# A change to a kernel

A Trainium2 kernel in raw Bass. Each change is traced through the code before it is run; then its result is given, and at the end why.

## The inputs

From the reference program:

~~~python
D_MODEL = 1024
BATCH = 1
SEQ = 256
DEPTH = 2
N_HEADS = 8
HEAD_DIM = D_MODEL // N_HEADS
ROT_DIM = HEAD_DIM // 4
ROPE_THETA = 500000.0
D_FF = ((8 * D_MODEL // 3 + 255) // 256) * 256
MOBA_BLOCK = 256
MOBA_TOPK = 3
MOBA_Q_CHUNK = 64
SB_Q_BLOCK = 128
N_A_LAYERS = DEPTH // 2
N_B_LAYERS = DEPTH - N_A_LAYERS
DEEPNORM_ALPHA = (2.0 * DEPTH) ** 0.25
DEEPNORM_BETA = (8.0 * DEPTH) ** -0.25
LN_EPS = 1e-5
N_SUB = 3
NEG_INF = -1e30
kernel_name = 'yoco_moba_stickbreak_macaron_deepnorm_adaln'
_drawn_inputs = setup_inputs
def setup_inputs(seed: int = 0) -> dict:
    key = jax.random.key(seed)
    ks = jax.random.split(key, 14)
    d, f = D_MODEL, D_FF
    nrm = jax.random.normal
    return {
        'x': nrm(ks[0], (BATCH, SEQ, d), jnp.float32),
        'c': nrm(ks[1], (BATCH, d), jnp.float32),
        'w_ada': nrm(ks[2], (DEPTH, d, 3 * N_SUB * d), jnp.float32) * (0.1 * d ** -0.5),
        'b_ada': nrm(ks[3], (DEPTH, 3 * N_SUB * d), jnp.float32) * 0.01,
        'ln_g': 1.0 + 0.02 * nrm(ks[4], (DEPTH, N_SUB, d), jnp.float32),
        'ln_b': 0.02 * nrm(ks[5], (DEPTH, N_SUB, d), jnp.float32),
        'w_ffn_in': nrm(ks[6], (DEPTH, 2, d, 2 * f), jnp.float32) * d ** -0.5,
        'w_ffn_out': nrm(ks[7], (DEPTH, 2, f, d), jnp.float32) * (f ** -0.5 * DEEPNORM_BETA),
        'w_qkv_a': nrm(ks[8], (N_A_LAYERS, d, 3 * d), jnp.float32) * d ** -0.5,
        'w_q_b': nrm(ks[9], (N_B_LAYERS, d, d), jnp.float32) * d ** -0.5,
        'w_kv_ada': nrm(ks[10], (d, 2 * d), jnp.float32) * (0.1 * d ** -0.5),
        'b_kv_ada': nrm(ks[11], (2 * d,), jnp.float32) * 0.01,
        'w_kv_b': nrm(ks[12], (d, 2 * d), jnp.float32) * d ** -0.5,
        'w_o': nrm(ks[13], (DEPTH, d, d), jnp.float32) * (d ** -0.5 * DEEPNORM_BETA),
    }
def setup_inputs(seed=0):
    import zlib
    import numpy as np
    out = dict(_drawn_inputs(seed))
    spreads = {}
    factors = {'b_ada': 8.0, 'b_kv_ada': 8.0}
    for name, (base, spread) in spreads.items():
        noise = np.random.default_rng([zlib.crc32(name.encode()), seed]).standard_normal(out[name].shape)
        drawn = base * np.exp(spread * noise) if base else spread * noise
        out[name] = __import__('jax').numpy.asarray(drawn.astype(out[name].dtype))
    for name, factor in factors.items():
        out[name] = (out[name] * factor).astype(out[name].dtype)
    return out
~~~

## The kernel

This version passes the check below. Parts that the changes do not touch are left out, as marked.

~~~python
import math
from contextlib import ExitStack
import numpy as np
import concourse.bass as bass
from concourse import mybir
F32 = mybir.dt.float32
F32R = mybir.dt.float32r
BF16 = mybir.dt.bfloat16
ACT = mybir.ActivationFunctionType
ALU = mybir.AluOpType
AX = mybir.AxisListType
P = 128
D = 1024
SEQ = 256
KT = D // P
TT = SEQ // P
HEADS = 8
DH = D // HEADS
# ... lines 19 to 26 left out
CH = 2048
RAW = 6
# ... lines 29 to 31 left out
FFN_CHUNKS = 3 * STEPS
N_FFN = [0] * 4
N_FFN[0] = 0
N_QKV = N_FFN[0] + FFN_CHUNKS
N_WO = [N_QKV + 12, 0]
N_FFN[1] = N_WO[0] + 4
N_KV = N_FFN[1] + FFN_CHUNKS
N_FFN[2] = N_KV + 8
N_Q = N_FFN[2] + FFN_CHUNKS
N_WO[1] = N_Q + 4
N_FFN[3] = N_WO[1] + 4
N_ALL = N_FFN[3] + FFN_CHUNKS
KV = 2
ORDER = [(0, 0), (0, 1), (0, 3), (0, 4), (0, 6), (0, 7), (0, 2), (0, 5),
# ... lines 46 to 48 left out
BIAS_AT = [{0: 0, KV: MODS, 1: MODS + 2}[layer] + j for layer, j in ORDER]
def unit(layer, j):
    return ORDER.index((layer, j))
# ... lines 52 to 58 left out
GATE_OF = [unit(0, 2), unit(0, 5), unit(0, 8), unit(1, 2), unit(1, 5), unit(1, 8)]
def kept(u):
    return sum(v not in GATE_OF for v in range(u + 1))
FIRST_UNIT = [unit(0, 3), unit(KV, 0), unit(1, 3), None]
GATE_W = [0.5, 1.0, 0.5, 0.5, 1.0, 0.5]
C_ID, C_TRI, C_CAUSAL, C_STRICT, C_KEEP, C_COS, C_SIN, C_ROT = (
# ... lines 65 to 67 left out
LAST_CHUNK = [N_FFN[0] + FFN_CHUNKS - 1, N_WO[0] + 3, N_FFN[1] + FFN_CHUNKS - 1,
              N_FFN[2] + FFN_CHUNKS - 1, N_WO[1] + 3, N_FFN[3] + FFN_CHUNKS - 1]
H_OF_FFN = [0, 2, 4, 6]
def build(nc, x, c, w_ada, b_ada, ln_g, ln_b, w_ffn_in, w_ffn_out, w_qkv_a, w_q_b,
          w_kv_ada, b_kv_ada, w_kv_b, w_o, consts, out):
    ctx = ExitStack()
    with ctx:
        def sb(name, shape, dt=F32):
            return ctx.enter_context(nc.sbuf_tensor(name, shape, dt))
        def sem(name):
            return ctx.enter_context(nc.semaphore(name))
# ... lines 79 to 84 left out
        x_sb = sb("x_sb", [P, TT, D])
# ... lines 86 to 94 left out
        qT = sb("qT", [P, HEADS, SEQ])
        kT = sb("kT", [P, HEADS, SEQ])
        v_sb = sb("v_sb", [P, TT, D])
# ... lines 98 to 101 left out
        cond = sb("cond", [P, 8])
        total = sb("total", [P, TT + 1])
        nmean = sb("nmean", [P, TT])
        sq = sb("sq", [P, TT])
        sd = sb("sd", [P, TT])
        rstd = sb("rstd", [P, TT])
        neg_ones = sb("neg_ones", [P, P])
        zeros = sb("zeros", [P, 512], BF16)
        masks = sb("masks", [P, 3, P], BF16)
        eps_t = sb("eps_t", [P, 1])
        mx = sb("mx", [P, HEADS, 2])
        nmx = sb("nmx", [P, HEADS, 2])
        rs = sb("rs", [P, HEADS, 2])
        rinv = sb("rinv", [P, HEADS, 2])
# ... lines 116 to 118 left out
        ident = cst[:, C_ID:C_ID + P]
        tri = cst[:, C_TRI:C_TRI + P]
        causal = cst[:, C_CAUSAL:C_CAUSAL + P]
        strict = cst[:, C_STRICT:C_STRICT + P]
        keep = cst[:, C_KEEP:C_KEEP + P]
        ident_b, causal_b, strict_b = (masks[:, i, :] for i in range(3))
# ... lines 125 to 132 left out
        z = qT[:, :, :].rearrange("p (t h) s -> p t (h s)", t=TT)
        h_fulls = [h_full[:, :, :], tmp[:, 0:1024].rearrange("p (k t) -> p k t", k=KT)]
        psum = ctx.enter_context(nc.psum_tensor("psum", [P, 8, 512], F32))
        gu = [psum[:, 0, :], psum[:, 1, :]]
# ... lines 137 to 139 left out
        y_tok = [psum[:, 4 + 2 * t:6 + 2 * t, :].rearrange("p b n -> p (b n)") for t in range(TT)]
# ... lines 141 to 144 left out
        w_used = sem("w_used")
# ... lines 146 to 151 left out
        masks_ready = sem("masks_ready")
        cst_in = sem("cst_in")
        x_in = sem("x_in")
        c_in = sem("c_in")
# ... lines 156 to 161 left out
        turned = sem("turned")
        h_act = sem("h_act")
        h_dve = sem("h_dve")
        h_hi_ready = sem("h_hi_ready")
        h_lo_ready = sem("h_lo_ready")
        coef_ready = sem("coef_ready")
        silu_ready = sem("silu_ready")
        a_ready = sem("a_ready")
# ... lines 170 to 175 stand in the diff
        sq_ready = sem("sq_ready")
        sd_ready = sem("sd_ready")
        xn_ready = sem("xn_ready")
        x_ready = sem("x_ready")
        out_done = sem("out_done")
        proj_kept = sem("proj_kept")
        rot_ready = sem("rot_ready")
        rope_done = sem("rope_done")
# ... lines 184 to 188 left out
        probT_kept = sem("probT_kept")
# ... lines 190 to 214 left out
        PROJ = ([(N_QKV + i, w_qkv_a[0], 256 * i) for i in range(12)],
                [(N_KV + i, w_kv_b, 256 * i) for i in range(8)],
                [(N_Q + i, w_q_b[0], 256 * i) for i in range(4)])
        @block.sync
        def _(sp):
            def load(n, halves, at=None):
                if at is not None or n >= RAW:
                    sp.wait_ge(w_lo_ready, n - RAW + 1 if at is None else at + (n - RAW + 1))
                else:
                    sp.wait_ge(acc_steps, 2 * n + 2)
                for half, src in enumerate(halves):
                    dst = raw[:, n % RAW, half * (CH // 2):(half + 1) * (CH // 2)]
                    sp.dma_start(dst.rearrange("p (k n) -> p k n", n=src.shape[2]), src).then_inc(raw_in[n % RAW], 16)
# ... lines 228 to 232 left out
            def load_ffn(f):
                w_in, w_out, n = w_ffn_in[f // 2, f % 2], w_ffn_out[f // 2, f % 2], N_FFN[f]
                load(n, inner_chunk(w_in, 0))
                load(n + 1, inner_chunk(w_in, P))
                peeled = 2 if f == 0 else 0
                for s in range(1, 1 + peeled):
                    load_step(w_in, w_out, n, s)
                with sp.Fori(0, (STEPS - 1 - peeled) // 2) as b:
                    for s in (1 + peeled, 2 + peeled):
                        load_step(w_in, w_out, n, s, b)
                load(n + FFN_CHUNKS - 1, rows_chunk(w_out, DFF - 256))
# ... lines 244 to 249 stand in the diff
                                                     1024 * (m // 4):1024 * (m // 4 + 1)]).then_inc(landed, 16)
                if m == 3:
                    sp.dma_start(cst[:, 0:P], consts[:, 0:P]).then_inc(cst_in, 16)
            for t in range(TT):
                sp.dma_start(x_sb[:, t, :], x[0, t * P:(t + 1) * P, :]).then_inc(x_in, 16)
            load_ffn(0)
            sp.dma_start(cst[:, P:], consts[:, P:]).then_inc(cst_in, 16)
            for n, w, at in PROJ[0]:
# ... lines 258 to 267 left out
            for t in range(TT):
                sp.wait_ge(x_ready, 2 * 5 + t + 1)
                sp.dma_start(out[0, t * P:(t + 1) * P, :], x_sb[:, t, :]).then_inc(out_done, 16)
            sp.wait_ge(out_done, 32)
        @block.gpsimd
        def _(pool):
            def load_unit(u):
                layer, j = ORDER[u]
                w, b = (w_kv_ada, b_kv_ada) if layer == KV else (w_ada[layer], b_ada[layer])
                if u in GATE_OF:
                    g = GATE_OF.index(u)
                    if g:
                        pool.wait_ge(acc_steps, 8 * GATE_OF[g - 1] + 1)
# ... lines 281 to 292 left out
        def _(act):
            def split_hi(n, at=0, turn=0):
                act.wait_ge(raw_in[n % RAW], 32 * (n // RAW + 1) + 16 + 32 * turn)
                if n >= SPL:
                    act.wait_ge(w_used, n + at - SPL + 1)
                nc.scalar.activation(w_hi[:, n % SPL, :], raw[:, n % RAW, :], ACT.Copy).then_inc(w_hi_ready, 1)
            def silu(f, n, s, t, at=0):
                act.wait_ge(w_used, (n + 3 * s - 1 if s else n) + t + 1 + at)
                nc.scalar.activation(silu_t[:, t, :], gu[t][:, 0:SEQ], ACT.Silu).then_inc(silu_ready, 1)
            def inner_hi(f, s, t, turn=0):
                act.wait_ge(a_ready, 2 * STEPS * f + 2 * s + t + 1 + 4 * turn)
                nc.scalar.activation(a_hi[:, s % 2, t, :], a_full[:, t, :], ACT.Copy).then_inc(a_hi_ready, 1)
            def ffn_step(f, n, s, at=0, turn=0):
                for t in range(2):
                    silu(f, n, s, t, at)
                    split_hi(n + 3 * s + 2 + t, at, turn)
                    inner_hi(f, s, t, turn)
                split_hi(n + 3 * s + 4, at, turn)
            def ffn(f):
                first_unit = FIRST_UNIT[f]
                n = N_FFN[f]
# ... lines 314 to 316 left out
                        ffn_step(f, n, s, at=6 * b, turn=b)
                    if first_unit is not None:
                        keep_unit(b + first_unit)
                load_ln_rows(NORM_OF_FFN[f])
                ffn_step(f, n, STEPS - 2)
                s = STEPS - 1
                silu(f, n, s, 0)
                inner_hi(f, s, 0)
# ... lines 325 to 333 stand in the diff
                nc.scalar.activation(modT[:, bass.ds(u, 1), :], misc[0][:, 0:KT].unsqueeze(1), ACT.Copy,
                                     scale=-1.0)\
                  .then_inc(mod_ready, 1)
            def load_ln_rows(i):
                if i:
                    act.wait_ge(x_ready, 2 * i)
                act.dma_start(g_row[:, :], ln_g[i // 3, i % 3, :].partition_broadcast(P)).then_inc(ln_row_in, 16)
                act.dma_start(b_row[:, :], ln_b[i // 3, i % 3, :].partition_broadcast(P)).then_inc(ln_row_in, 16)
            def keep_gate(i):
                act.wait_ge(unit_out, GATE_OF[i] + 1)
                nc.scalar.activation(gate[:, :], misc2, ACT.Copy, scale=-GATE_W[i], bias=GATE_W[i])\
                  .then_inc(gate_ready, 1)
            def h_modulate(i, t):
                act.wait_ge(turned, 4 * i + 2 * t + 1)
                act.wait_ge(coef_ready, i + 1)
                for k in range(KT // 2):
                    last = nc.scalar.activation(h_fulls[t][:, k, :], tr_bank[t][0][:, k * P:(k + 1) * P], ACT.Identity,
                                                scale=coef[:, i, 0, k:k + 1], bias=coef[:, i, 1, k:k + 1])
                last.then_inc(h_act, 1)
            def h_hi(i, t):
                act.wait_ge(h_act, 2 * i + t + 1)
                nc.scalar.activation(hT_hi[:, 0:4, t * P:(t + 1) * P], h_fulls[t][:, 0:4, :], ACT.Copy)\
                  .then_inc(h_hi_ready, 1)
                act.wait_ge(h_dve, 2 * i + t + 1)
                nc.scalar.activation(hT_hi[:, 4:8, t * P:(t + 1) * P], h_fulls[t][:, 4:8, :], ACT.Copy)\
                  .then_inc(h_hi_ready, 1)
            def deviation(i, t):
                act.wait_ge(mean_ready, 2 * i + t + 1)
                nc.scalar.activation(y_tok[t], z[:, t, :], ACT.Square, bias=nmean[:, t:t + 1],
                                     accum_out=sq[:, t:t + 1]).then_inc(sq_ready, 1)
                act.wait_ge(sq_ready, 2 * i + t + 1)
                nc.scalar.activation(sd[:, t:t + 1], sq[:, t:t + 1], ACT.Sqrt, scale=1.0 / D, bias=eps_t[:, 0:1])\
# ... lines 366 to 380 stand in the diff
            for block_, row, b, first, rows in ((0, 0, b_ada[0], 0, 72), (0, 72, b_kv_ada, 0, 8),
                                                (1, 0, b_kv_ada, 8, 8), (1, 8, b_ada[1], 0, 72)):
                act.dma_start(tmp[row:row + rows, (2 + block_) * P:(3 + block_) * P],
                              b.rearrange("(k p) -> k p", p=P)[first:first + rows, :]).then_inc(rows_in, 16)
            act.wait_ge(c_in, 16)
            nc.scalar.activation(cond[:, :], cond[:, :], ACT.Silu).then_inc(cond_ready, 1)
            act.wait_ge(rows_turned, 1)
# ... lines 388 to 404 stand in the diff
                if i == 0:
                    act.wait_ge(x_ready, 2)
# ... lines 407 to 412 stand in the diff
                    act.wait_ge(probT_ready, h - 1)
                nc.scalar.activation(prob[:, h % 2, 0:P], y[h % 2][:, 0:P], ACT.Exp, scale=SCALE,
                                     bias=nmx[:, h, 0:1], accum_out=rs[:, h, 0:1])
                nc.scalar.activation(prob[:, h % 2, P:384], y[h % 2][:, P:384], ACT.Exp, scale=SCALE,
                                     bias=nmx[:, h, 1:2], accum_out=rs[:, h, 1:2]).then_inc(exp_done, 1)
            def keep_probT(h):
                act.wait_ge(probT_ready, h + 1)
                nc.scalar.activation(qT[:, h, :], y[2 + h % 2][:, 0:SEQ], ACT.Copy)
# ... lines 421 to 431 stand in the diff
            for h in range(4):
                keep_yT(0, h)
            keep_gate(1)
            split_hi(N_WO[0] + 2)
            keep_yT(0, 4)
            keep_yT(0, 5)
            split_hi(N_WO[0] + 3)
            keep_yT(0, 6)
            keep_yT(0, 7)
            split_hi(N_WO[0] + 4)
            norm(1, 2, LAST_CHUNK[1])
            nc.scalar.preload_act_table(ACT.Silu)
            ffn(1)
            norm(2, 3, LAST_CHUNK[2])
            n = N_KV
            for i in range(8):
                split_hi(n + i + 2)
# ... lines 449 to 454 stand in the diff
                                         ACT.Copy).then_inc(proj_kept, 1)
                else:
# ... lines 457 to 464 stand in the diff
            nc.scalar.preload_act_table_set("natural_log_exp_and_others")
            n = N_Q
            def stick_logs(h):
                act.wait_ge(z_ready, h + 1)
                if h >= 2:
                    act.wait_ge(pv_ready, HEADS + h - 1)
                nc.scalar.activation(prob[:, h % 2, :], y[h % 4][:, 0:384], ACT.Abs).then_inc(abs_done, 1)
# ... lines 472 to 477 left out
                nc.scalar.activation(prob[:, h % 2, :], y[h % 4][:, 0:384], ACT.Exp).then_inc(weight_ready, 1)
            for i in range(4):
                split_hi(n + i + 2)
                act.wait_ge(w_used, n + i + 1)
                if i == 0:
                    act.wait_ge(x_ready, 2 * 3 + 2)
                nc.scalar.activation(qT[:, 2 * i:2 * i + 2, :], gu[i % 2].rearrange("p (h t) -> p h t", h=2),
# ... lines 485 to 491 stand in the diff
                if 1 <= h <= HEADS:
                    stick_weights(h - 1)
                if h >= 2:
                    keep_yT(1, h - 2)
# ... lines 496 to 501 stand in the diff
            deviation(5, 0)
            deviation(5, 1)
        @block.vector
        def _(dve):
            steps = [0]
            def own(instruction):
                steps[0] += 1
                instruction.then_inc(dve_step, 1)
                dve.wait_ge(dve_step, steps[0])
            def split_lo(n, at=0):
                dve.wait_ge(w_hi_ready, n + at + 1)
                nc.vector.tensor_tensor(w_lo[:, n % SPL, :], raw[:, n % RAW, :], w_hi[:, n % SPL, :].bitcast(F32),
                                        ALU.subtract).then_inc(w_lo_ready, 1)
            def accumulate(u, q, gate_i=None):
                sums = acc[:, :]
                if isinstance(u, int) and u < STAGED // 4:
                    src, landed = staged(4 * u + q)
                    dve.wait_ge(landed, 16)
                    if u == 0:
                        sums = acc0
                else:
                    src = ada[:, q % 2, :, :]
                    dve.wait_ge(ada_in[q % 2], 32 * u + (16 * (q // 2) + 16 - 8 * STAGED))
                    if q == 0:
                        dve.wait_ge(unit_out, u)
                for r in range(2):
                    factor = cond[:, 2 * q + r:2 * q + r + 1]
                    if q == 0 and r == 0:
                        if gate_i is None:
                            nc.vector.tensor_scalar(sums, src[:, r, :], factor, None, ALU.mult).then_inc(acc_steps, 1)
                            continue
                        dve.wait_ge(bias_in, 16 * gate_i + 16)
                        base = bias0[:, :]
                    else:
                        dve.wait_ge(acc_steps, 8 * u + 2 * q + r)
                        base = sums
                    nc.vector.scalar_tensor_tensor(out=sums, in0=src[:, r, :], scalar=factor, in1=base,
                                                   op0=ALU.mult, op1=ALU.add).then_inc(acc_steps, 1)
# ... lines 540 to 556 left out
            def inner(f, s, t, turn=0):
                dve.wait_ge(silu_ready, 2 * STEPS * f + 2 * s + t + 1 + 4 * turn)
                nc.vector.tensor_tensor(a_full[:, t, :], gu[t][:, SEQ:2 * SEQ], silu_t[:, t, :], ALU.mult)\
                  .then_inc(a_ready, 1)
# ... lines 561 to 564 left out
            def ffn_step(f, n, s, at=0, turn=0, u=None, parts=((), (), ()), gate_i=None):
                for t in range(2):
                    inner(f, s, t, turn)
                    for q in parts[t]:
                        accumulate(u, q, gate_i)
                    split_lo(n + 3 * s + 2 + t, at)
                    inner_lo(f, s, t, turn)
                for q in parts[2]:
                    accumulate(u, q, gate_i)
                split_lo(n + 3 * s + 4, at)
            def ffn(f, operands):
                n, i, first_unit = N_FFN[f], NORM_OF_FFN[f], FIRST_UNIT[f]
                ffn_step(f, n, 0)
                if f in (1, 3):
                    for t in range(TT):
# ... lines 580 to 583 left out
                            ffn_step(f, n, s, at=6 * b, turn=b)
                    else:
                        u = b + first_unit
                        ffn_step(f, n, 1, at=6 * b, turn=b, u=u, parts=((0,), (1,), ()))
                        ffn_step(f, n, 2, at=6 * b, turn=b, u=u, parts=((2,), (3,), ()))
                ffn_step(f, n, STEPS - 2, u=GATE_OF[i], parts=((0, 1), (2,), (3,)), gate_i=i)
                s = STEPS - 1
                inner(f, s, 0)
# ... lines 592 to 599 stand in the diff
            def h_modulate(i, t):
                dve.wait_ge(turned, 4 * i + 2 * t + 2)
                dve.wait_ge(coef_ready, i + 1)
                for k in range(KT // 2, KT):
                    last = nc.vector.tensor_scalar(h_fulls[t][:, k, :], tr_bank[t][1][:, (k - 4) * P:(k - 3) * P],
                                                   coef[:, i, 0, k:k + 1], coef[:, i, 1, k:k + 1], ALU.mult, ALU.add)
                last.then_inc(h_dve, 1)
            def h_lo(i, t):
# ... lines 608 to 626 left out
            def residual_second(i):
                dve.wait_ge(w_used, LAST_CHUNK[i] + 1)
# ... lines 629 to 643 left out
            def norm(i, h, last_chunk):
# ... lines 645 to 647 left out
                h_modulate(h, 0)
                normalise(i, 1)
                h_lo(h, 0)
                h_modulate(h, 1)
                h_lo(h, 1)
                split_lo(last_chunk + 2)
# ... lines 654 to 666 left out
            def keep_yT(layer, h):
                dve.wait_ge(yT_hi_ready, HEADS * layer + h + 1)
                nc.vector.tensor_tensor(hT_lo[:, h, :], gu[h % 2][:, 0:SEQ], hT_hi[:, h, :].bitcast(F32),
                                        ALU.subtract).then_inc(yT_lo_ready, 1)
            nc.vector.memset(eps_t[:, :], EPS)
            nc.vector.memset(neg_ones[:, :], -1.0)
            nc.vector.memset(zeros[:, :], 0.0)
            nc.vector.memset(bias0[:, :], 0.0).then_inc(set_up, 1)
            dve.wait_ge(cond_ready, 1)
            for u in range(2):
                for q in range(4):
                    accumulate(u, q)
            dve.wait_ge(rows_ready, 1)
# ... lines 680 to 688 stand in the diff
            n = N_QKV
            def rope(i):
                side = (qT, kT)[i // 4][0:ROT, 2 * (i % 4):2 * (i % 4) + 2, :]
                two = [ROT, 2, SEQ]
                dve.wait_ge(rot_ready, i + 1)
                if i:
                    dve.wait_ge(rope_done, i)
                own(nc.vector.tensor_tensor(rope_t.rearrange("p (h t) -> p h t", h=2),
                                            misc[i % 2][0:ROT, :].rearrange("p (h t) -> p h t", h=2),
                                            sin_t.unsqueeze(1).to_broadcast(two), ALU.mult))
                own(nc.vector.tensor_tensor(side, side, cos_t.unsqueeze(1).to_broadcast(two), ALU.mult))
                nc.vector.tensor_tensor(side, side, rope_t.rearrange("p (h t) -> p h t", h=2), ALU.add)\
                  .then_inc(rope_done, 1)
            for i in range(8):
                split_lo(n + i + 2)
                if i >= 1:
                    rope(i - 1)
# ... lines 706 to 718 stand in the diff
                own(nc.vector.reduce_max(mx[:, h, 1:2], y[h % 2][:, P:384], AX.X))
                nc.vector.tensor_scalar(nmx[:, h, :], mx[:, h, :], -SCALE, None, ALU.mult).then_inc(nmax_ready, 1)
            def soft_scale(h):
                dve.wait_ge(exp_done, h + 1)
                own(nc.vector.reciprocal(rinv[:, h, :], rs[:, h, :]))
                nc.vector.tensor_scalar(prob[:, h % 2, 0:P], prob[:, h % 2, 0:P], rinv[:, h, 0:1], None, ALU.mult)
                nc.vector.tensor_scalar(prob[:, h % 2, P:384], prob[:, h % 2, P:384], rinv[:, h, 1:2], None,
                                        ALU.mult).then_inc(prob_ready, 1)
            for i in range(4):
# ... lines 728 to 734 stand in the diff
                keep_yT(0, h)
            split_lo(N_WO[0] + 2)
            keep_yT(0, 4)
            keep_yT(0, 5)
            split_lo(N_WO[0] + 3)
            keep_yT(0, 6)
            keep_yT(0, 7)
            split_lo(N_WO[0] + 4)
# ... lines 743 to 745 left out
            for i in range(8):
                split_lo(N_KV + i + 2)
# ... lines 748 to 752 left out
            for t in range(TT):
                h_modulate(4, t)
            for t in range(TT):
                h_lo(4, t)
            ffn(2, (5,))
            norm(3, 5, LAST_CHUNK[3])
            for i in range(4):
                split_lo(N_Q + i + 2)
# ... lines 761 to 767 stand in the diff
                dve.wait_ge(ln1p_done, h + 1)
                own(nc.vector.scalar_tensor_tensor(out=sp_t[:, h % 2, :], in0=y[h % 4][:, 0:384], scalar=0.0,
                                                   in1=prob[:, h % 2, :], op0=ALU.max, op1=ALU.add))
                nc.vector.tensor_tensor(sp_t[:, h % 2, 0:P], sp_t[:, h % 2, 0:P], keep, ALU.mult)
                nc.vector.tensor_tensor(sp_t[:, h % 2, SEQ:384], sp_t[:, h % 2, SEQ:384], keep, ALU.mult)\
                  .then_inc(keepsum_ready, 1)
# ... lines 774 to 779 stand in the diff
                split_lo(N_WO[1] + j + 2)
            norm(4, 6, LAST_CHUNK[4])
            ffn(3, ())
            last_norm(5)
        @block.tensor
        def _(pe):
            def three(dst, stat, mov, start, stop):
                (s_hi, s_lo), (m_hi, m_lo) = stat, mov
                nc.tensor.matmul(dst, s_hi, m_hi, start=start, stop=False)
                nc.tensor.matmul(dst, s_hi, m_lo, start=False, stop=False)
                return nc.tensor.matmul(dst, s_lo, m_hi, start=False, stop=stop)
            def w_cols(n, k, j, inner):
                at, width = (j * 1024 + k * P if inner else k * 256 + j * P), P
# ... lines 793 to 803 left out
            def turn_tile(src, t, ready=None):
                for k in range(KT):
                    if ready and k % 4 == 0:
                        pe.wait_ge(ready[0], ready[1] + k // 4)
                    last = nc.tensor.transpose(tr_bank[t][k // 4][:, (k % 4) * P:(k % 4 + 1) * P],
                                               src[:, t, k * P:(k + 1) * P], ident)
                    if k % 4 == 3:
                        last.then_inc(turned, 1)
            def sum_unit(u, sums=acc):
                pe.wait_ge(acc_steps, 8 * u + 8)
                for k in range(KT):
                    last = nc.tensor.matmul(misc[0][:, k:k + 1], sums[:, k * P:(k + 1) * P], neg_ones[:, 0:1],
                                            start=True, stop=True)
                last.then_inc(unit_out, 1)
            def spread_gate(i):
                pe.wait_ge(acc_steps, 8 * GATE_OF[i] + 8)
                for half in range(2):
                    last = nc.tensor.matmul(misc[half], neg_ones[:, :], acc[:, half * 512:(half + 1) * 512],
                                            start=True, stop=True)
                last.then_inc(unit_out, 1)
            def columns_out(n, dst, inner=False, at=0, h=None):
                pe.wait_ge(w_lo_ready, n + at + 1)
                for j in range(2):
                    for k in range(KT):
                        if h is not None and j == 0 and k % 4 == 0:
                            pe.wait_ge(h_lo_ready, 4 * h + 3 + k // 4)
# ... lines 830 to 847 stand in the diff
                    hi, lo = operand(j, t)
                    for half in halves:
                        m = w_rows(n, j, half)
                        dst = y[2 * t + half]
                        nc.tensor.matmul(dst, hi, m[0], start=first and j == 0, stop=False)
                        nc.tensor.matmul(dst, hi, m[1], start=False, stop=False)
                        end = nc.tensor.matmul(dst, lo, m[0], start=False, stop=last and j == 1)
                return end
            def last_pair(n, operands, waits):
                for c in range(2):
                    pe.wait_ge(w_lo_ready, n + c + 1)
                    pe.wait_ge(*waits[c])
                    end = add_rows(n + c, operands[c], 0, last=c == 1)
                end.then_inc(y_ready, 1)
                for half in range(2):
                    for c in range(2):
                        end = add_rows(n + c, operands[c], 1, last=c == 1, halves=(half,))
                        if half == 1:
                            end.then_inc(w_used, 1)
                    if half == 0:
                        end.then_inc(y_ready, 1)
            def in_tile(f, n, s, t, at=0, turn=0):
                pe.wait_ge(a_ready, 2 * STEPS * f + 2 * s + t - 1 + 4 * turn)
                columns_out(n + 3 * s - 1 + t, gu[t], inner=True, at=at)
            def inner(s):
                return lambda j, t: (a_hi[:, s % 2, j, t * P:(t + 1) * P], a_lo[:, s % 2, j, t * P:(t + 1) * P])
            def inner_done(f, s, turn=0):
                return a_lo_ready, 2 * STEPS * f + 2 * s + 2 + 4 * turn
            def ffn_out(f, n, s, at=0, turn=0):
                pe.wait_ge(*inner_done(f, s, turn))
                pe.wait_ge(w_lo_ready, n + 3 * s + 4 + at + 1)
                add_rows(n + 3 * s + 4, inner(s), 0)
                add_rows(n + 3 * s + 4, inner(s), 1).then_inc(w_used, 1)
            def ffn(f, src, ready):
                n, first_unit = N_FFN[f], FIRST_UNIT[f]
                first_pair(n, H_OF_FFN[f], src, ready, inner=True)
# ... lines 884 to 894 left out
                ffn_out(f, n, STEPS - 3)
                for t in range(2):
                    in_tile(f, n, STEPS - 1, t)
                pe.wait_ge(mod_ready, kept(GATE_OF[NORM_OF_FFN[f]]))
                spread_gate(NORM_OF_FFN[f])
                last_pair(n + FFN_CHUNKS - 2, (inner(STEPS - 2), inner(STEPS - 1)),
                          (inner_done(f, STEPS - 2), inner_done(f, STEPS - 1)))
# ... lines 902 to 907 stand in the diff
                nc.tensor.matmul(gu[h % 2][:, P:SEQ], v_sb[:, 1, h * DH:(h + 1) * DH], second, start=False, stop=True)\
                  .then_inc(pv_ready, 1)
            def heads_pair(j):
                return lambda jj, t: h_tok(2 * j + jj, t)
            def output_rows(layer, j):
                pe.wait_ge(yT_lo_ready, HEADS * layer + 2 * j + 2)
                pe.wait_ge(w_lo_ready, N_WO[layer] + j + 1)
                add_rows(N_WO[layer] + j, heads_pair(j), 0, first=j == 0)
                add_rows(N_WO[layer] + j, heads_pair(j), 1, first=j == 0).then_inc(w_used, 1)
            def output_end(layer):
                last_pair(N_WO[layer] + 2, (heads_pair(2), heads_pair(3)),
                          ((yT_lo_ready, HEADS * layer + 6), (yT_lo_ready, HEADS * layer + 8)))
            pe.wait_ge(set_up, 1)
            pe.wait_ge(cst_in, 16)
            pe.wait_ge(rows_in, 96)
            for r in range(2):
                last = nc.tensor.transpose(misc[1][:, 48 * r:48 * r + 48], tmp[0:48, r * P:(r + 1) * P],
                                           ident[0:48, 0:48])
            for block_ in range(2):
                last = nc.tensor.transpose(misc[1][:, 96 + 80 * block_:176 + 80 * block_],
                                           tmp[0:80, (2 + block_) * P:(3 + block_) * P], ident[0:80, 0:80])
            last.then_inc(rows_turned, 1)
# ... lines 930 to 934 left out
            pe.wait_ge(x_in, 16 * TT)
            turn_tile(x_sb, 0)
            turn_tile(x_sb, 1)
            ffn(0, None, None)
            def rotate(i):
                pe.wait_ge(proj_kept, i + 1)
                if i >= 2:
                    pe.wait_ge(rope_done, i - 1)
                nc.tensor.matmul(misc[i % 2], rot_m,
# ... lines 944 to 955 stand in the diff
                s = y[h % 2]
                nc.tensor.matmul(s[:, 0:P], qT[:, h, 0:P], kT[:, h, 0:P], start=True, stop=False)
                nc.tensor.matmul(s[:, 0:P], ident_b, causal_b, start=False, stop=True)
                nc.tensor.matmul(s[:, P:384], qT[:, h, P:SEQ], kT[:, h, :], start=True, stop=False)
                nc.tensor.matmul(s[:, SEQ:384], ident_b, causal_b, start=False, stop=True).then_inc(score_ready, 1)
            def turn_probs(h):
                pe.wait_ge(prob_ready, h + 1)
                if h >= 2:
                    pe.wait_ge(probT_kept, h - 1)
                for b in range(3):
# ... lines 966 to 984 stand in the diff
                for h in (2 * j + 4, 2 * j + 5):
                    weigh_values(0, h, qT[:, h, :], kT[:, h, 0:P])
            output_end(0)
            ffn(1, z, normed(1))
            first_pair(N_KV, 3, z, normed(2))
            for i in range(2, 8):
                if i == 7:
                    pe.wait_ge(x_ready, 2 * 2 + 2)
                    turn_tile(x_sb, 0)
                    turn_tile(x_sb, 1)
                pe.wait_ge(proj_kept, 12 + i - 1)
# ... lines 996 to 1009 stand in the diff
                nc.tensor.matmul(s[:, 0:SEQ], kT[:, h, 0:P], qT[:, h, :], start=True, stop=True)
                nc.tensor.matmul(s[:, SEQ:384], kT[:, h, P:SEQ], qT[:, h, P:SEQ], start=False, stop=True,
                                 skip_group_check=True).then_inc(z_ready, 1)
            def stick_log_weights(h):
                pe.wait_ge(keepsum_ready, h + 1)
                s, first, second = y[h % 4], sp_t[:, h % 2, 0:SEQ], sp_t[:, h % 2, SEQ:384]
                for dst, stat, mov in ((s[:, 0:SEQ], tri, first), (s[:, P:SEQ], neg_ones[:, :], second),
                                       (s[:, SEQ:384], tri, second), (s[:, 0:P], ident_b, strict_b),
                                       (s[:, SEQ:384], ident_b, strict_b)):
                    last = nc.tensor.matmul(dst, stat, mov, start=False, stop=True, skip_group_check=True)
                last.then_inc(stick_ready, 1)
            for h in range(HEADS + 2):
                if h < HEADS:
                    stick_scores(h)
                if h >= 2:
                    pe.wait_ge(weight_ready, h - 1)
# ... lines 1026 to 1031 stand in the diff
            ffn(3, z, normed(4))
_INS = ["x", "c", "w_ada", "b_ada", "ln_g", "ln_b", "w_ffn_in", "w_ffn_out", "w_qkv_a", "w_q_b",
        "w_kv_ada", "b_kv_ada", "w_kv_b", "w_o"]
def shape_constants():
    row, col = np.arange(P)[:, None], np.arange(P)[None, :]
    a = np.zeros((P, C_ALL), np.float32)
    a[:, C_ID:C_ID + P] = row == col
    a[:, C_TRI:C_TRI + P] = np.where(row >= col, -1.0, 0.0)
# ... lines 1040 to 1067 left out
~~~

## The check

Each version is built for the chip and then run in the instruction-level simulator with its race detector on. The run must end, and the outputs must be finite and agree with the reference within bounds. A version can fail by a data race, a semaphore race, a deadlock, NaN or inf, wrong values, a read of memory that it has not written, or a refusal by the build. The simulator fills memory that was never written with NaN and refuses most reads of bytes that still belong to an earlier tile.

## Change 1, to the kernel above

~~~diff
--- before.py
+++ after.py
@@ -170,6 +170,7 @@
         a_hi_ready = sem("a_hi_ready")
         a_lo_ready = sem("a_lo_ready")
         gate_ready = sem("gate_ready")
+        kv_tile_done = sem("kv_tile_done")
         y_ready = sem("y_ready")
         dve_step = sem("dve_step")
         mean_ready = sem("mean_ready")
@@ -244,6 +245,7 @@
             def load_wo(layer):
                 for j in range(4):
                     load(N_WO[layer] + j, rows_chunk(w_o[layer], 256 * j))
+            sp.dma_start(cond[:, :], c.rearrange("a (p k) -> p (a k)", k=8)).then_inc(c_in, 16)
             for m in range(STAGED):
                 dst, landed = staged(m)
                 sp.dma_start(dst, ada_view(w_ada[0])[:, 2 * (m % 4):2 * (m % 4) + 2,
@@ -325,9 +327,9 @@
                 split_hi(n + 3 * s + 2)
                 silu(f, n, s, 1)
                 inner_hi(f, s, 1)
-                nc.scalar.preload_act_table(ACT.Sqrt)
                 if f < 3:
                     split_hi(n + 3 * s + 3)
+                nc.scalar.preload_act_table(ACT.Sqrt)
                 keep_gate(NORM_OF_FFN[f])
             def keep_unit(u):
                 act.wait_ge(unit_out, u + 1)
@@ -366,15 +368,16 @@
                   .then_inc(sd_ready, 1)
             def norm(i, h, last_chunk):
                 deviation(i, 0)
+                h_modulate(h, 0)
                 deviation(i, 1)
-                for t in range(TT):
-                    h_modulate(h, t)
-                    h_hi(h, t)
+                h_hi(h, 0)
+                h_modulate(h, 1)
+                h_hi(h, 1)
                 split_hi(last_chunk + 2)
             def keep_yT(layer, h):
                 act.wait_ge(pv_ready, HEADS * layer + h + 1)
                 nc.scalar.activation(hT_hi[:, h, :], gu[h % 2][:, 0:SEQ], ACT.Copy).then_inc(yT_hi_ready, 1)
-            act.dma_start(cond[:, :], c.rearrange("a (p k) -> p (a k)", k=8)).then_inc(c_in, 16)
+            nc.scalar.preload_act_table(ACT.Silu)
             for r, w in enumerate((ln_g, ln_b)):
                 act.dma_start(tmp[0:48, r * P:(r + 1) * P], w.rearrange("l s (k p) -> (l s k) p", p=P))\
                    .then_inc(rows_in, 16)
@@ -388,17 +391,19 @@
             nc.scalar.activation(rowsT[:, :], misc[1][:, 0:256], ACT.Copy).then_inc(rows_ready, 1)
             keep_unit(0)
             keep_unit(1)
+            split_hi(0)
             h_modulate(0, 0)
             h_hi(0, 0)
             h_modulate(0, 1)
             h_hi(0, 1)
-            split_hi(0)
             split_hi(1)
             ffn(0)
             norm(0, 1, LAST_CHUNK[0])
             n = N_QKV
-            for i in range(8):
+            for i in range(9):
                 split_hi(n + i + 2)
+                if i == 8:
+                    break
                 if i == 3:
                     load_ln_rows(1)
                 act.wait_ge(w_used, n + i + 1)
@@ -407,6 +412,11 @@
                 nc.scalar.activation((qT, kT)[i // 4][:, 2 * (i % 4):2 * (i % 4) + 2, :],
                                      gu[i % 2].rearrange("p (h t) -> p h t", h=2), ACT.Copy).then_inc(proj_kept, 1)
             nc.scalar.preload_act_table(ACT.Exp)
+            def keep_v(i):
+                act.wait_ge(w_used, n + 8 + i + 1)
+                nc.scalar.activation(v_sb[:, :, 256 * i:256 * i + 256],
+                                     gu[i % 2].rearrange("p (t n) -> p t n", t=2), ACT.Copy).then_inc(proj_kept, 1)
+            keep_v(0)
             def soft_exp(h):
                 act.wait_ge(nmax_ready, h + 1)
                 if h >= 2:
@@ -421,11 +431,11 @@
                 nc.scalar.activation(kT[:, h, 0:P], y[2 + h % 2][:, SEQ:384], ACT.Copy).then_inc(probT_kept, 1)
             for i in range(4):
                 soft_exp(2 * i)
-                split_hi(n + 8 + i + 2)
+                if i < 3:
+                    split_hi(n + 8 + i + 3)
                 soft_exp(2 * i + 1)
-                act.wait_ge(w_used, n + 8 + i + 1)
-                nc.scalar.activation(v_sb[:, :, 256 * i:256 * i + 256],
-                                     gu[i % 2].rearrange("p (t n) -> p t n", t=2), ACT.Copy).then_inc(proj_kept, 1)
+                if i < 3:
+                    keep_v(i + 1)
                 keep_probT(2 * i)
                 keep_probT(2 * i + 1)
             nc.scalar.preload_act_table(ACT.Sqrt)
@@ -449,6 +459,10 @@
                 if i == 7:
                     h_modulate(4, 0)
                     h_modulate(4, 1)
+                    act.wait_ge(kv_tile_done, 1)
+                    h_hi(4, 0)
+                    act.wait_ge(w_used, n + 8)
+                    h_hi(4, 1)
                 act.wait_ge(w_used, n + i + 1)
                 if i < 4:
                     nc.scalar.activation(kT[:, 2 * i:2 * i + 2, :], gu[i % 2].rearrange("p (h t) -> p h t", h=2),
@@ -457,8 +471,6 @@
                     nc.scalar.activation(v_sb[:, :, 256 * (i - 4):256 * (i - 4) + 256],
                                          gu[i % 2].rearrange("p (t n) -> p t n", t=2), ACT.Copy)\
                       .then_inc(proj_kept, 1)
-            h_hi(4, 0)
-            h_hi(4, 1)
             nc.scalar.preload_act_table(ACT.Silu)
             ffn(2)
             norm(3, 5, LAST_CHUNK[3])
@@ -485,7 +497,6 @@
                                      ACT.Copy, scale=SCALE).then_inc(proj_kept, 1)
             load_ln_rows(4)
             split_hi(N_WO[1] + 2)
-            keep_gate(4)
             for h in range(HEADS + 2):
                 if h < HEADS:
                     stick_logs(h)
@@ -496,6 +507,7 @@
             nc.scalar.preload_act_table(ACT.Sqrt)
             for j in range(1, 3):
                 split_hi(N_WO[1] + j + 2)
+            keep_gate(4)
             norm(4, 6, LAST_CHUNK[4])
             nc.scalar.preload_act_table(ACT.Silu)
             ffn(3)
@@ -592,8 +604,8 @@
                 inner_lo(f, s, 0)
                 for h in operands:
                     coefficients(h)
+                inner(f, s, 1)
                 split_lo(n + 3 * s + 2)
-                inner(f, s, 1)
                 inner_lo(f, s, 1)
                 if f < 3:
                     split_lo(n + 3 * s + 3)
@@ -680,9 +692,9 @@
             coefficients(0)
             for t in range(TT):
                 h_modulate(0, t)
+            split_lo(0)
             for t in range(TT):
                 h_lo(0, t)
-            split_lo(0)
             split_lo(1)
             ffn(0, (1,))
             norm(0, 1, LAST_CHUNK[0])
@@ -706,13 +718,14 @@
                 if i == 0:
                     new_x(0, 0)
                     new_x(0, 1)
+                    dve.wait_ge(cst_in, 32)
+                    for m, mask in enumerate((ident, causal, strict)):
+                        last = nc.vector.tensor_copy(masks[:, m, :], mask)
+                    last.then_inc(masks_ready, 1)
                 if 2 <= i < 6:
                     accumulate(GATE_OF[1], i - 2, 1)
             rope(7)
-            dve.wait_ge(cst_in, 32)
-            for i, mask in enumerate((ident, causal, strict)):
-                last = nc.vector.tensor_copy(masks[:, i, :], mask)
-            last.then_inc(masks_ready, 1)
+            split_lo(n + 10)
             def soft_max(h):
                 dve.wait_ge(score_ready, h + 1)
                 nc.vector.reduce_max(mx[:, h, 0:1], y[h % 2][:, 0:P], AX.X)
@@ -728,7 +741,8 @@
                 soft_max(2 * i)
                 soft_max(2 * i + 1)
                 soft_scale(2 * i)
-                split_lo(n + 8 + i + 2)
+                if i < 3:
+                    split_lo(n + 8 + i + 3)
                 soft_scale(2 * i + 1)
             coefficients(2)
             for h in range(4):
@@ -761,7 +775,6 @@
                 if i == 0:
                     new_x(3, 0)
                     new_x(3, 1)
-                accumulate(GATE_OF[4], i, 4)
             coefficients(6)
             split_lo(N_WO[1] + 2)
             def stick_sums(h):
@@ -774,6 +787,8 @@
             for h in range(HEADS + 2):
                 if h < HEADS:
                     stick_sums(h)
+                    if h % 2 == 1:
+                        accumulate(GATE_OF[4], h // 2, 4)
                 if h >= 2:
                     keep_yT(1, h - 2)
             for j in range(1, 3):
@@ -830,18 +845,22 @@
                         last = three(dst[:, j * SEQ:(j + 1) * SEQ], w_cols(n, k, j, inner), h_all(k),
                                      k == 0, k == KT - 1)
                 last.then_inc(w_used, 1)
-            def tokens_out(n, dst):
+            def tokens_out(n, dst, signal_first=False):
                 pe.wait_ge(w_lo_ready, n + 1)
                 for t in range(TT):
                     for k in range(KT):
                         last = three(dst[:, t * 256:(t + 1) * 256], h_tok(k, t), w_wide(n, k),
                                      k == 0, k == KT - 1)
+                    if t == 0 and signal_first:
+                        last.then_inc(kv_tile_done, 1)
                 last.then_inc(w_used, 1)
             def first_pair(n, h, src, ready, inner=False):
                 if src is not None:
                     for t in range(TT):
                         turn_tile(src, t, ready(t))
                 for c in range(2):
+                    if c == 1 and n == N_FFN[2]:
+                        pe.wait_ge(proj_kept, 20)
                     columns_out(n + c, gu[c], inner, h=None if c else h)
             def add_rows(n, operand, t, first=False, last=False, halves=(0, 1)):
                 for j in range(2):
@@ -902,6 +921,8 @@
             def normed(i):
                 return lambda t: (xn_ready, 4 * i + 2 * t + 1)
             def weigh_values(layer, h, first, second):
+                if layer == 0:
+                    pe.wait_ge(probT_kept, h + 1)
                 if h >= 2:
                     pe.wait_ge(yT_lo_ready, HEADS * layer + h - 1)
                 nc.tensor.matmul(gu[h % 2][:, 0:SEQ], v_sb[:, 0, h * DH:(h + 1) * DH], first, start=True, stop=False)
@@ -944,12 +965,12 @@
                                  (qT, kT)[i // 4][0:ROT, 2 * (i % 4):2 * (i % 4) + 2, :].rearrange("p h t -> p (h t)"),
                                  start=True, stop=True).then_inc(rot_ready, 1)
             first_pair(N_QKV, 1, z, normed(0))
+            pe.wait_ge(cst_in, 32)
             rotate(0)
             for i in range(2, 8):
                 pe.wait_ge(proj_kept, i - 1)
                 columns_out(N_QKV + i, gu[i % 2])
                 rotate(i - 1)
-            rotate(7)
             def scores(h):
                 if h >= 2:
                     pe.wait_ge(exp_done, h - 1)
@@ -966,19 +987,24 @@
                     last = nc.tensor.transpose(y[2 + h % 2][:, b * P:(b + 1) * P], prob[:, h % 2, b * P:(b + 1) * P],
                                                ident)
                 last.then_inc(probT_ready, 1)
+            def values_out(i):
+                pe.wait_ge(proj_kept, 8 + i - 1)
+                tokens_out(N_QKV + 8 + i, gu[i % 2])
+            values_out(0)
+            rotate(7)
+            pe.wait_ge(masks_ready, 1)
             pe.wait_ge(rope_done, 8)
-            pe.wait_ge(masks_ready, 1)
             for i in range(4):
                 scores(2 * i)
                 scores(2 * i + 1)
-                pe.wait_ge(proj_kept, 8 + i - 1)
-                tokens_out(N_QKV + 8 + i, gu[i % 2])
+                if i < 3:
+                    values_out(i + 1)
+                else:
+                    pe.wait_ge(proj_kept, 12)
+                    for h in range(4):
+                        weigh_values(0, h, qT[:, h, :], kT[:, h, 0:P])
                 turn_probs(2 * i)
                 turn_probs(2 * i + 1)
-            pe.wait_ge(proj_kept, 12)
-            pe.wait_ge(probT_kept, HEADS)
-            for h in range(4):
-                weigh_values(0, h, qT[:, h, :], kT[:, h, 0:P])
             spread_gate(1)
             for j in range(2):
                 output_rows(0, j)
@@ -996,14 +1022,13 @@
                 if i < 4:
                     columns_out(N_KV + i, gu[i % 2])
                 else:
-                    tokens_out(N_KV + i, gu[i % 2])
-            pe.wait_ge(proj_kept, 20)
+                    tokens_out(N_KV + i, gu[i % 2], signal_first=i == 7)
+            pe.wait_ge(proj_kept, 19)
             ffn(2, None, None)
             first_pair(N_Q, 5, z, normed(3))
             for i in range(2, 4):
                 pe.wait_ge(proj_kept, 20 + i - 1)
                 columns_out(N_Q + i, gu[i % 2])
-            spread_gate(4)
             pe.wait_ge(proj_kept, 24)
             def stick_scores(h):
                 s = y[h % 4]
@@ -1026,6 +1051,7 @@
                     weigh_values(1, h - 2, prob[:, h % 2, 0:SEQ], prob[:, h % 2, SEQ:384])
                 if 1 <= h <= HEADS:
                     stick_log_weights(h - 1)
+            spread_gate(4)
             for j in range(2):
                 output_rows(1, j)
             output_end(1)
~~~

### Trace

1. Hunks in the diff's order.
- New semaphore `kv_tile_done`.
- The load of `cond` (`c_in`) moves from the scalar queue to the sync queue.
- In ACT `ffn`, `preload_act_table(ACT.Sqrt)` goes after the split.
- In ACT `norm`, `h_modulate(h, 0)` comes between the deviations.
- ACT start: a Silu preload, and `split_hi(0)` earlier.
- ACT QKV loop runs to 9 for one more split. `keep_v(0)` comes before the softmax; `split_hi(n+8+i+3)` and `keep_v(i+1)` run only for i < 3.
- ACT KV loop: `h_hi(4, t)` moves inside at i = 7, gated by `kv_tile_done` and `w_used`.
- ACT `keep_gate(4)` moves after the stick loop.
- DVE: `inner(f, s, 1)` before a split, `split_lo(0)` earlier, masks at i = 0, `split_lo(n+10)` before the softmax, `accumulate(GATE_OF[4], ...)` in the stick loop.
- PE: `tokens_out` gets `signal_first`, `first_pair` a wait for `proj_kept` 20, `weigh_values` a wait for `probT_kept`. `values_out(0)` precedes `rotate(7)`. `weigh_values(0, 0..3)` moves into the i = 3 trip before `turn_probs(6)` and `turn_probs(7)`. `proj_kept` 20 becomes 19 before `ffn(2)`. `spread_gate(4)` moves later.

2. `cond` load. The writer is now `sp.dma_start(cond...).then_inc(c_in, 16)`, with no wait before it. ACT still has `act.wait_ge(c_in, 16)` before its Silu. One increment of 16 remains, because the scalar-queue one was removed. This closes on the full 16, as the Trainium skill's DMA page requires for landed data.

3. `norm` on ACT. Does `h_modulate(h, 0)` before `deviation(i, 1)` stall? It waits for `turned >= 4h+1`, which comes from the PE turning z tile 0 after `xn_ready >= 4i+1`. DVE prints `h_modulate(h, 0)` before `normalise(i, 1)`, so DVE itself modulates tile 0 before it needs the second tile's deviation. The lines of `normalise` and the head of DVE `norm` are left out, so the tile 0 path cannot be traced fully. Nothing printed makes it depend on `sq_ready` of tile 1.

4. Split counts in QKV, n = N_QKV. ACT splits chunks n+2 to n+10 in the loop, then n+11, n+12, n+13 for i = 0, 1, 2. DVE does n+2 to n+9, then n+10, then n+11 to n+13. Next is `N_WO[0]+2` = n+14 on both. The sequences agree, with no chunk split twice or skipped.

5. `values_out`. `values_out(0)` waits for `proj_kept >= 7` and writes gu[0], last read by ACT's seventh keep (i = 6). `values_out(1)` waits for 8, which frees gu[1]. `values_out(2)` waits for 9, which is `keep_v(0)`, and `values_out(3)` for 10. The weights of `values_out(0)` need chunk n+8, which DVE splits at i = 6 after `rope(5)`'s predecessors. `rope(7)` needs `rotate(7)`, which follows `values_out(0)`. None of those waits on `rope(7)` in turn. The first of the moved projections gets through.

6. Masks. DVE waits for `cst_in` 32 at i = 0. The second constants DMA is issued after `load_ffn(0)` and before the QKV loads, so it arrives. PE waits for `masks_ready` 1 before `scores`. Closed.

7. Softmax trips on the three queues.
- Trip 0: PE `scores(0)`, `scores(1)`, `values_out(1)`, `turn_probs(0)`, `turn_probs(1)`. ACT `soft_exp(0)`, split n+11, `soft_exp(1)`, `keep_v(1)`, `keep_probT(0)`, `keep_probT(1)`. DVE maxima, scale 0, split, scale 1. `turn_probs(0)` needs `prob_ready` 1, from `soft_scale(0)`, from `exp_done` 1. This advances.
- Trip 2: PE `scores(4)` waits for `exp_done >= 3`, met by trip 1. `values_out(3)` needs chunk n+11, split in trip 0. `turn_probs(4)` waits for `probT_kept >= 3`, met by `keep_probT(2)`. After it `proj_kept` reaches 8+4 = 12 through `keep_v(3)`.
- Trip 3: PE `scores(6)`, `scores(7)`, then `pe.wait_ge(proj_kept, 12)`, which is met.

8. Trip 3 continues with `for h in range(4): weigh_values(0, h, ...)` ahead of `turn_probs(6)`. For h = 0 and 1, `pe.wait_ge(probT_kept, h + 1)` needs 1 and 2, kept in trip 0. Both issue and raise `pv_ready` to 2.

9. Does h = 2 get through? `probT_kept >= 3` is met. Next is `if h >= 2: pe.wait_ge(yT_lo_ready, HEADS * layer + h - 1)`, with layer = 0, so `yT_lo_ready >= 1`. That is raised by DVE `keep_yT(0, 0)`, which begins with `dve.wait_ge(yT_hi_ready, 1)`. `yT_hi_ready` is first raised by ACT `keep_yT(0, 0)`, which stands after the whole ACT loop of four trips.

10. Where is ACT by then? In trip 3 it runs `soft_exp(6)` (needs `probT_ready >= 5`, met by `turn_probs(4)`), has no split and no `keep_v`, and runs `soft_exp(7)` (needs 6, met). Then `keep_probT(6)` executes `act.wait_ge(probT_ready, 7)`. The seventh increment is `turn_probs(6)`, on the PE queue behind `weigh_values(0, 2)`. PE waits for `yT_lo_ready`, DVE for `yT_hi_ready`, and ACT for `probT_ready`.

11. Could another engine break the cycle? DVE finishes `soft_scale(6)`, `soft_scale(7)` and `coefficients(2)`, then stops in `keep_yT(0, 0)`. The printed lines between ACT's loop and its `for h in range(4): keep_yT(0, h)` are only the Sqrt preload. No other printed increment of `yT_lo_ready` or `probT_ready` exists. Each queue holds its wait in program order, so the cycle is closed on every schedule. Before the change, all `turn_probs` calls were ahead of the first `weigh_values`, and that order is lost.

12. Later places, briefly. In the KV loop, `h_hi(4, 0)` overwrites `hT_hi` columns 0 to 127 after `kv_tile_done`, which follows t = 0 matmuls of chunk 7. `h_hi(4, 1)` follows `w_used` n+8. `proj_kept` 19 before `ffn(2)` frees gu[0], and the new wait for 20 frees gu[1] before c = 1. `accumulate(GATE_OF[4], h // 2, 4)` gives q = 0 to 3, and `spread_gate(4)` with `keep_gate(4)` follow on their queues. `spread_gate(4)` comes after the stick loop, as does the accumulation. These are reached only after step 10's stop.

13. Weighing: nothing certain is met before the softmax of the first attention. The only partly unseen item is the tile 0 path of `norm`, and its failure would also be a stall. The cycle of steps 9 and 10 is deterministic, so the forecast is a hang in layer 0 attention, with PE waiting before `weigh_values(0, 2)`.

Verdict before the run: it deadlocks (chance of passing: 2 in 100).

### Result

The version deadlocked.

~~~text
DeadlockException: Deadlock detected!
simulate(): machine quiescent with 34 timeline(s) still parked — deadlock:
  core 0 I-1101: parked on SemWait { wait: SyncWait { sync_type: semaphore, id: 154, ant_name: Some("probT_ready"), wait_mode: sem_ge_imm, wait_value: Some(7), wait_reg: None }, receive_overhead_ns: 8 }
  core 0 I-2348: parked on SemWait { wait: SyncWait { sync_type: semaphore, id: 157, ant_name: Some("yT_hi_ready"), wait_mode: sem_ge_imm, wait_value: Some(1), wait_reg: None }, receive_overhead_ns: 7 }
[cut]
~~~

## Trying a fix

Steps 9 and 10 found it: parked `probT_ready` 7 is ACT's `keep_probT(6)`, and parked `yT_hi_ready` 1 is DVE's `keep_yT(0, 0)`; the cut message hides PE's wait. Heads 2 and 3 must follow both `turn_probs` calls; heads 0 and 1 need no `yT_lo_ready` and may stay early.

~~~diff
--- before.py
+++ after.py
@@ -1002,8 +1002,10 @@
                 else:
                     pe.wait_ge(proj_kept, 12)
-                    for h in range(4):
+                    for h in range(2):
                         weigh_values(0, h, qT[:, h, :], kT[:, h, 0:P])
                 turn_probs(2 * i)
                 turn_probs(2 * i + 1)
+            for h in range(2, 4):
+                weigh_values(0, h, qT[:, h, :], kT[:, h, 0:P])
             spread_gate(1)
             for j in range(2):
~~~

`turn_probs(6)` and `turn_probs(7)` now follow only heads 0 and 1, so ACT reaches `keep_yT(0, 0)` and DVE can release heads 2 and 3. `output_rows(0, 0)` reuses banks read by `keep_probT(7)`; its wait for `yT_lo_ready` 2 orders it after ACT's `keep_yT(0, 0)`, which follows that copy. The remaining risk is a fault further on that the hang hid, chiefly in the overlapped KV tile or in `norm`. Chance of passing: 86 in 100.

The patched version passed the check.

The run confirms that the cycle is gone and that no later place of the change fails the check; the patched version was not run on a chip. The patch cures the fault: heads 2 and 3 now wait behind `turn_probs(7)`, and only their early place is given up, while heads 0 and 1 keep theirs. No other hunk was tested alone, so none is proven singly.

## Why change 1 failed

The deciding rule is in the code: each queue meets its waits in program order, so a wait whose increment depends on a later line of the same queue never ends. The first kernel was protected by having every `turn_probs` ahead of the first `weigh_values`. The Trainium skill's page on debugging hangs names unsatisfiable semaphore waits as a cause of hangs, so a chip would hang too (not run).

The trace in hindsight. Steps 8 to 11 decided it, and the cause is the one reported. One sentence of step 12 is false: it puts the accumulation after the stick loop, as with `spread_gate(4)`, but DVE calls `accumulate(GATE_OF[4], h // 2, 4)` inside its stick loop, at odd h below `HEADS`, as step 1 says. The forecast does not rest on it. Step 13 is also wrong to call the tile 0 path of `norm` the only partly unseen item: the body of `coefficients(2)`, which step 11 lets DVE finish, is left out as well. The parked wait for `yT_hi_ready` 1 shows that DVE got past it. Step 3 rested partly on left-out lines of `norm` and `normalise`, and said so. The failing run stopped before the later places of step 12. The patched version passes with those lines unchanged, so the simulator raised no fault in them; that settles nothing about a chip.

To carry over. When calls that wait are moved ahead of calls that signal on one queue, unroll each moved call and follow each of its waits, an index-dependent one such as that under `if h >= 2` included, through the other queues to see whether it needs an increment that now stands behind it.
